# A change to a kernel

A Trainium2 kernel in raw Bass. Each change is traced through the code before it is run; then its result is given, and at the end why.

## The inputs

From the reference program:

~~~python
D_MODEL = 1024
BATCH = 1
SEQ = 2048
DEPTH = 1
DEC_BATCH = 8
DEC_SEQ = 8
PAST_LEN = 4096
PAGE_SIZE = 128
SSM_WIDTH = D_MODEL // 2
SSM_GROUP = 16
N_SSM_GROUPS = SSM_WIDTH // SSM_GROUP
SSM_STATE = 64
ATTN_WIDTH = D_MODEL - SSM_WIDTH
HEAD_DIM = 64
N_HEADS = ATTN_WIDTH // HEAD_DIM
N_KV_HEADS = 2
GQA = N_HEADS // N_KV_HEADS
KV_WIDTH = N_KV_HEADS * HEAD_DIM
IN_WIDTH = SSM_WIDTH + ATTN_WIDTH + 2 * KV_WIDTH
WINDOW = 128
BLOCK = 128
NUM_BUCKETS = 32
MAX_DISTANCE = 128
N_EXPERT_GROUPS = 4
EXPERTS_PER_GROUP = 4
N_EXPERTS = N_EXPERT_GROUPS * EXPERTS_PER_GROUP
TOP_K = 2
D_EXPERT = 256
N_MOD = 6
EPS = 1e-6
NEG_INF = -1e30
kernel_name = "hymba_s5_swa_sink_hmoe_decode_step"
~~~

The reference program's inputs, by name, type and shape:

~~~text
x_prompt: float32 [1, 2048, 1024]
x_sample: float32 [8, 8, 1024]
cache_k: float32 [1, 8, 128, 2, 64]
cache_v: float32 [1, 8, 128, 2, 64]
state_ssm_re: float32 [1, 8, 32, 64]
state_ssm_im: float32 [1, 8, 32, 64]
c_prompt: float32 [1, 1024]
c_sample: float32 [8, 1024]
rel_bias_table: float32 [32, 8]
w_ada: float32 [1, 1024, 6144]
b_ada: float32 [1, 6144]
g_pre_mix: float32 [1, 1024]
g_post_mix: float32 [1, 1024]
g_pre_ffn: float32 [1, 1024]
g_post_ffn: float32 [1, 1024]
w_in: float32 [1, 1024, 1280]
ssm_lam_re: float32 [1, 32, 64]
ssm_lam_im: float32 [1, 32, 64]
ssm_log_dt: float32 [1, 32]
ssm_b_re: float32 [1, 32, 64, 16]
ssm_b_im: float32 [1, 32, 64, 16]
ssm_c_re: float32 [1, 32, 16, 64]
ssm_c_im: float32 [1, 32, 16, 64]
ssm_d: float32 [1, 512]
w_glu: float32 [1, 512, 512]
b_glu: float32 [1, 512]
attn_sinks: float32 [1, 8]
g_ssm_out: float32 [1, 512]
g_attn_out: float32 [1, 512]
w_out: float32 [1, 1024, 1024]
w_group_router: float32 [1, 1024, 4]
b_group_router: float32 [1, 4]
w_expert_router: float32 [1, 1024, 4, 4]
b_expert_router: float32 [1, 4, 4]
w_exp_gate: float32 [1, 16, 1024, 256]
w_exp_up: float32 [1, 16, 1024, 256]
w_exp_down: float32 [1, 16, 256, 1024]
~~~

## The kernel

This version passes the check below. Parts that the changes do not touch are left out, as marked.

~~~python
import math
from contextlib import ExitStack
import numpy as np
import concourse.bass as bass
from concourse import mybir
F32 = mybir.dt.float32
F32R = mybir.dt.float32r
BF16 = mybir.dt.bfloat16
I32 = mybir.dt.int32
U32 = mybir.dt.uint32
ALU = mybir.AluOpType
ACT = mybir.ActivationFunctionType
AX = mybir.AxisListType
P = 128
D = 1024
KD = D // P
SEQ = 2048
DB, DT = 8, 8
NS = DB * DT
NPT = SEQ // P
NT = NPT + 1
TOK = NT * P
SW = 512
# ... lines 24 to 26 left out
HD = 64
NG, GC, NST = 32, 16, 64
L = 8
NCH = SEQ // L
WIN = 128
NBUCKET = 32
NH, NKV, GQ = 8, 2, 4
NE, EPG, NEG_ = 16, 4, 4
# ... lines 35 to 37 left out
class Semaphores:
    def __init__(self, nc):
        self.nc, self.held = nc, []
    def __enter__(self):
        return self
    def get(self, name):
        self.held.append(self.nc.alloc_semaphore(name=name))
# ... lines 45 to 51 left out
class Stage:
    def __init__(self, nc, top, tag):
        self.nc, self.top, self.tag, self.stack = nc, top, tag, ExitStack()
# ... lines 55 to 58 left out
    def sb(self, name, shape, dt=F32):
        return self.stack.enter_context(self.nc.sbuf_tensor(f"{self.tag}_{name}", shape, dt))
    def ps(self, name, shape, dt=F32):
        return self.stack.enter_context(self.nc.psum_tensor(f"{self.tag}_{name}", shape, dt))
    def sem(self, name):
        return self.top.get(f"{self.tag}_{name}")
# ... lines 65 to 78 left out
        self.rc, self.before = (s.stack.enter_context(s.nc.sbuf_tensor(f"route_{n}", [P, w], F32, side="right")) for n, w in (("rc", RCW), ("before", P)))
# ... lines 80 to 85 left out
class Steps:
    def __init__(self, eng, sem):
        self.eng, self.sem, self.base, self.n = eng, sem, 0, 0
# ... lines 89 to 99 left out
def mod_row(T, row, r=0, n=P):
# ... lines 101 to 124 left out
def front(nc, T, top, cT):
    with Stage(nc, top, "fr") as s:
# ... lines 127 to 204 left out
        def _(sp):
# ... lines 206 to 209 left out
            def store(t):
                sp.wait_ge(out_v, t + 3 if t == NPT - 1 else t + 1)
                sp.dma_start(pv[:, t, :], proj[:, (t + 1) % 2, :]).then_inc(stored[(t + 1) % 2], 16)
            def spread(c):
                sp.wait_ge(kq_v, c * 2 + 2)
                if c >= 3:
                    sp.wait_ge(rec_out[c % 3], c // 3 * 16)
                for j in range(0, L, 2):
                    sp.dma_start(*band(c, j)).then_inc(kq_moved[c % 2], 16)
# ... lines 219 to 276 left out
        def _(pool):
# ... lines 278 to 298 left out
            def spread(c):
                pool.wait_ge(kq_v, c * 2 + 2)
                for j in range(1, L, 2):
                    pool.dma_start(*band(c, j)).then_inc(kq_pool[c % 2], 16)
            for c in range(NCK):
# ... lines 304 to 306 left out
                wide = [P, 2, L, GC]
# ... lines 308 to 314 left out
                wide = [P, 2, 16, 16]
# ... lines 316 to 324 left out
        def _(act):
# ... lines 326 to 339 left out
            def move(t):
                act.wait_ge(t_done, t + 2 if t else 1)
                if t:
                    act.wait_ge(squared, t + 2)
                    load_x(t + 2)
                else:
                    act.wait_ge(squared, 1)
                    load_x(1)
                if t >= 2:
                    act.wait_ge(mm_done, (t - 1) * 3)
                for h in range(2):
                    A(hi[:, t % 2, 4 * h:4 * h + 4, :], ps_t[:, h, :].rearrange("p (k n) -> p k n", k=4), ACT.Copy).then_inc(moved_a, 1)
            def move_s():
                act.wait_ge(t_done, 2)
                load_x(2)
                for h in range(2):
                    A(sT[:, 4 * h:4 * h + 4, :], ps_t[:, h, 0:4 * SR].rearrange("p (k n) -> p k n", k=4), ACT.Copy).then_inc(sT_ready, 1)
            def out(t):
# ... lines 358 to 360 left out
                for c, (c0, n) in enumerate(cols):
                    act.wait_ge(mm_done, t * 3 + c + 1)
                    A(proj[:, (t + 1) % 2, c0:c0 + n], ps_m[:, c, 0:n], ACT.Copy, scale=st[:, (t + 1 if t else 0) % 4, 3:4]).then_inc(out_a, 1)
            def out_s():
                act.wait_ge(s_mm, SAMPLE_MM)
                for c, (c0, n) in enumerate(cols):
                    A(proj[0:SR, 0, c0:c0 + n], ps_x[0:SR, c, 0:n], ACT.Copy).then_inc(s_out, 1)
            def bias_row():
                for c, (c0, n) in enumerate(cols):
                    act.wait_ge(s_mm, BIAS_MM + c)
                    A(biasB[:, c0:c0 + n], ps_x[:, c, 0:n], ACT.Copy).then_inc(s_out, 1)
            def tables(c):
                act.wait_ge(kq_mm, c + 1)
                n = R(c % 3, "N")
                A(n[:, :, 0:P], ps_n[:, c % 2], ACT.Copy).then_inc(n_out, 1)
                A(n[:, :, P:], ps_n[:, c % 2, :, 0:NST], ACT.Copy).then_inc(n_out, 1)
                A(R(c % 3, "H0"), h0[:, 0, :, c * 2:c * 2 + 2].rearrange("q b g -> q g b"), ACT.Copy).then_inc(n_out, 1)
# ... lines 378 to 380 left out
                A(kq[:, c % 2], ps_k[0:GC, c % 2], ACT.Copy).then_inc(kq_a, 1)
            act.wait_ge(c_loaded, 48)
            A(c_act, c_in, ACT.Silu).then_inc(c_ready, 1)
            def split(k):
                act.wait_ge(w_in[k], 16)
                A(whi[:, k, :], raw[k], ACT.Copy, scale=gcol[:, k:k + 1]).then_inc(rounded, 1)
# ... lines 387 to 537 left out
        def _(dve):
# ... lines 539 to 550 left out
            def mean(n):
                R = slice(0, NS) if n == 1 else slice(0, P)
                dve.wait_ge(squared, n + 1)
                vec.tensor_scalar(st[R, n % 4, 1:2], st[R, n % 4, 0:1], 1.0 / D, EPS, ALU.mult, ALU.add).then_inc(meaned, 1)
            def invert(n):
                R = slice(0, NS) if n == 1 else slice(0, P)
# ... lines 557 to 569 left out
            def move(t):
                for h in range(2):
                    part = slice(4 * h, 4 * h + 4)
                    dve.wait_ge(moved_a, t * 2 + h + 1)
                    vec.tensor_tensor(lo[:, t % 2, part, :], ps_t[:, h, :].rearrange("p (k n) -> p k n", k=4),
                                      hi[:, t % 2, part, :].bitcast(F32), ALU.subtract).then_inc(moved_v, 1)
# ... lines 576 to 653 left out
            def powers():
# ... lines 655 to 661 left out
                for m in (1, 2, 4):
                    dst, src = slice(m + 1, 2 * m + 1), slice(1, m + 1)
# ... lines 664 to 666 left out
            def power_tables():
                up, down = slice(0, NST), slice(NST, P)
                st_.mark(vec.tensor_copy(PP[up, :, :], pw[up, 0, :, :]))
                st_.mark(vec.tensor_copy(PP[down, :, :], pw[down, 1, :, :]))
                st_.mark(vec.tensor_scalar(QQ[up, :, :], pw[up, 1, :, :], -1.0, None, ALU.mult, ALU.bypass))
# ... lines 672 to 677 left out
            def inputs():
# ... lines 679 to 694 left out
                wide = [P, NG, GC]
                a, b = (t[:, :].rearrange("p (g c) -> p g c", g=NG) for t in (t1, t2))
                cmul(Bb[:, 0], Bb[:, 1], Bm[:, 0], Bm[:, 1], fr.unsqueeze(2).broadcast_to(wide), fi.unsqueeze(2).broadcast_to(wide), a, b)
                wide = [P, DB, NG]
                ts(V("si"), pw[:, 1, L, :], sgn[:, 0:1], -1.0, ALU.mult, ALU.mult)
                tt(hpre, h0[:, 0, :, :], pw[:, 0, L, :].unsqueeze(1).broadcast_to(wide), ALU.mult)
                a = t1[:, 0:DB * NG].rearrange("p (b g) -> p b g", b=DB)
                tt(a, h0[:, 1, :, :], V("si").unsqueeze(1).broadcast_to(wide), ALU.mult)
                tt(hpre, hpre, a, ALU.add)
                dve.sem_inc(singles, 1)
            def turns(levels):
# ... lines 706 to 711 left out
                for m in levels:
                    n = min(m, 15 - m) if m else 1
                    dst, src = slice(m + 1, m + n + 1), slice(1, n + 1)
# ... lines 715 to 734 left out
            def tables(c):
                b, gs = c % 3, slice(c * 2, c * 2 + 2)
# ... lines 737 to 740 left out
                def powers_times(m, p, q, n):
                    wide = [P, 2, n, GC]
                    x_, y_ = (t[:, 0:2 * n * GC].rearrange("p (g t c) -> p g t c", g=2, t=n) for t in (t1, t2))
                    p, q = (a[:, :, gs].rearrange("p t g -> p g t").unsqueeze(3).broadcast_to(wide) for a in (p, q))
                    st_.mark(vec.tensor_tensor(x_, m[:, 0, gs, :].unsqueeze(2).broadcast_to(wide), p, ALU.mult))
                    then(vec.tensor_tensor(y_, m[:, 1, gs, :].unsqueeze(2).broadcast_to(wide), q, ALU.mult))
# ... lines 747 to 754 left out
                wide = [P, 2, 16, 16]
                x_, y_ = (t[:, :].rearrange("p (g a b) -> p g a b", g=2, a=16) for t in (t1, t2))
                big = [Ea[:, r, NG + c * 2:NG + c * 2 + 2, :].unsqueeze(3).broadcast_to(wide) for r in range(2)]
                small = [Ea[:, r, gs, :].unsqueeze(2).broadcast_to(wide) for r in range(2)]
# ... lines 759 to 770 left out
            move(0)
# ... lines 772 to 784 left out
            move(1)
# ... lines 786 to 789 left out
            for t in range(1, NPT):
                if t + 1 < NPT:
                    move(t + 1)
# ... lines 793 to 808 left out
BW = 3 * WIN
RB = NH * BW
def bucket_onehot():
    out = np.zeros((NBUCKET + 1, BW), np.float32)
    half = NBUCKET // 2
    for m in range(BW):
        d = 2 * WIN - 1 - m
        if 0 <= d <= WIN:
            log = math.log(max(d, 1) / half) / math.log(WIN / half)
            out[d if d < half else min(half + int(log * (NBUCKET - half)), NBUCKET - 1), m] = 1.0
        else:
# ... lines 820 to 849 stand in the diff
class AttentionFirst:
    def __init__(self, held):
        sb = held.sb
        self.ident, self.sink, self.bias = sb("ident", [P, P]), sb("sink", [P, NH]), sb("bias", [P, NH, 2 * WIN])
        self.qk = sb("qk", [P, 2, AW + KVW])
        self.arrived, self.kv_stored, self.scan_stored = held.sem("first"), held.sem("kv_stored"), held.sem("scan_stored")
# ... lines 856 to 859 left out
    def load_bias(self, sp, T):
        for h in range(NH):
            sp.dma_start(self.bias[:, h, :], bias_view(T, P, h, 2 * WIN)).then_inc(self.arrived, 16)
# ... lines 863 to 868 left out
    def finish(self, sp):
        sp.wait_ge(self.arrived, (2 + NH) * 16)
        sp.wait_ge(self.kv_stored, 4 * 16)
class ScanResults:
    def __init__(self, s, stored):
        sb = s.sb
        self.fin, self.fins, self.mod = sb("fin", [NG, P]), sb("fins", [P, 2, P]), sb("mod", [P, 2, 512])
        self.u, self.us = sb("u", [P, 2, L, SW]), sb("us", [DB, L, SW])
        self.y, self.ys = sb("y", [P, 2, L, SW]), sb("ys", [DB, L, SW])
        self.stored = stored
    def store_y(self, sp, T, b):
        c = slice(b * SW // 4, (b + 1) * SW // 4)
# ... lines 881 to 888 left out
    def store_rest(self, sp, T):
# ... lines 890 to 893 left out
        for r, part in enumerate(("re", "im")):
            c = slice(r * NST, (r + 1) * NST)
            sp.dma_start(T[f"o_ssm_{part}_prompt"][0, 0], self.fin[:, c]).then_inc(self.stored, 16)
            for n in range(2):
                dst = T[f"o_ssm_{part}_sample"].rearrange("a b g p -> (a b g) p")[n * P:(n + 1) * P, :]
# ... lines 899 to 902 left out
def s5(nc, T, top, cT, first, proj_stored):
    with Stage(nc, top, "s5") as s:
# ... lines 905 to 909 left out
        uT, yT = s.sb("uT", [P, U5, NCH + DB]), s.sb("yT", [P, 2, NCH + DB])
        w1, w2, G = s.sb("w1", [P, 2, NCH]), s.sb("w2", [P, 2, NCH]), s.sb("G", [P, 2, NCH])
        A, B = s.sb("A", [P, 2, NCH + DB]), s.sb("B", [P, 2, NCH])
        r8 = s.sb("r8", [P, NG])
        lastA, lastB, ss = s.sb("lastA", [P, NG]), s.sb("lastB", [P, NG]), s.sb("ss", [P, DB, NG])
        hp = s.sb("hp", [P, DB, NG])
        w, gains = s.sb("w", [P, 2, 2048]), s.sb("gains", [P, 2, 512])
        ps_u, ps_s, ps_w = s.ps("ps_u", [P, 3, P]), s.ps("ps_s", [P, 2, 512]), s.ps("ps_w", [P, 2, 512])
# ... lines 918 to 924 stand in the diff
        last_ready, edges, fin_mm, fin_out, cT_out = (s.sem(n) for n in ("last_ready", "edges", "fin_mm", "fin_out", "cT_out"))
# ... lines 926 to 932 stand in the diff
        CB = SW // 4
        NUNIT = 2 * KD
        def R(q, name):
            a, n = REC[name]
            return rec[:, q, a:a + n]
        def cols(g):
            return slice(g * GC, (g + 1) * GC)
        @blk.sync
        def _(sp):
            def load_rec(g):
# ... lines 943 to 952 stand in the diff
                k, half = n % KD, n // KD
                width = 1024 if half else 2048
                sp.dma_start(w[:, n % 2, 0:width], T["w_ada"][0, k * P:(k + 1) * P, (half + 1) * 2048:(half + 1) * 2048 + width]).then_inc(w_in[n % 2], 16)
# ... lines 956 to 986 stand in the diff
                    first.keep_cache(sp, T, "k" if g == 18 else "v")
                if g == 21:
                    sp.wait_ge(folded, 1)
# ... lines 990 to 997 left out
        def _(act):
            C = nc.scalar.activation
            def gather(g):
# ... lines 1001 to 1008 stand in the diff
                if g >= 2:
                    act.wait_ge(y_done, g - 1)
                act.wait_ge(rec_in[g % U5], g // U5 * 16 + 16)
                C(A[:, g % 2, NCH:], R(g % U5, "H0"), ACT.Copy).then_inc(h_ready, 1)
            def out(g):
                act.wait_ge(y_done, g + 1)
# ... lines 1015 to 1020 stand in the diff
                C(ys[:, :, cols(g)], ps_y[0:DB, 2 * P:3 * P].rearrange("p (j c) -> p j c", j=L), ACT.Copy).then_inc(y_out, 1)
            act.wait_ge(loaded, 2 * 16)
# ... lines 1023 to 1025 left out
            for g in range(NG):
                if g + 3 < NG:
                    gather(g + 3)
                if g + 1 < NG:
                    before(g + 1)
                out(g)
# ... lines 1032 to 1038 stand in the diff
                pe.wait_ge(ug_ready, g * 2 + 2)
                if g:
                    pe.wait_ge(uT_ready, g)
# ... lines 1042 to 1044 left out
            def contribute(g):
# ... lines 1046 to 1051 left out
                nc.tensor.matmul(ps_s[:, g % 2, 0:NCH + DB], rec[:, q, a:a + P], uT[:, q, :], start=True, stop=True)
                nc.tensor.matmul(ps_w[:, g % 2, 0:NCH], rec[:, q, a + NST:a + NST + P], uT[:, q, 0:NCH], start=True, stop=True).then_inc(states, 1)
            def back(g):
# ... lines 1055 to 1060 stand in the diff
                pe.wait_ge(a_ready, g + 1)
                pe.wait_ge(h_ready, g + 1)
# ... lines 1063 to 1069 stand in the diff
            def last_states():
                pe.wait_ge(edges, 1)
                pe.wait_ge(tail_in, 3 * 16)
                nc.tensor.matmul(ps_s[0:NG, 0, 0:P], lastA[:, :], ident[:, :], start=True, stop=False)
                nc.tensor.matmul(ps_s[0:NG, 0, 0:P], lastB[:, :], swap[:, :], start=False, stop=True)
                for n in range(2):
                    last = nc.tensor.transpose(ps_s[:, 0, (n + 1) * P:(n + 2) * P], ss[:, 4 * n:4 * n + 4, :].rearrange("q b g -> q (b g)"), ident[:, :])
# ... lines 1077 to 1084 stand in the diff
                for a in range(4):
                    last = nc.tensor.matmul(ps_f[32 * a:32 * a + 32, 0:width], cT[:, n % KD, :], w[:, n % 2, a * width:(a + 1) * width],
                                            start=(n % KD == 0), stop=(n % KD == KD - 1))
# ... lines 1088 to 1091 left out
            for g in range(NG):
# ... lines 1093 to 1096 left out
                    contribute(g + 2)
                if g == NG - 1:
                    last_states()
                unflip(g)
                if g % 2:
                    modulate(g // 2)
        @blk.gpsimd
        def _(pool):
            nc.gpsimd.memset(mod[:, :, :], 0.0).then_inc(cleared, 1)
            nc.gpsimd.memset(gains[:, :, :], 0.0).then_inc(cleared, 1)
            pool.wait_ge(cleared, 2)
            for n, width in enumerate((512, 256)):
# ... lines 1109 to 1115 left out
            for g in range(NG):
# ... lines 1117 to 1123 left out
                nc.gpsimd.tensor_tensor(lastB[:, g:g + 1], G[:, par, NCH - 1:], sin[:, NCH - 1:], ALU.mult).then_inc(lastb_ready, 1)
                nc.gpsimd.tensor_tensor(B[:, par, 1:], G[:, par, 0:NCH - 1], sin[:, 0:NCH - 1], ALU.mult).then_inc(b_ready, 1)
        @blk.vector
        def _(dve):
# ... lines 1128 to 1134 stand in the diff
                q = g % U5
                dve.wait_ge(flipped, g + 1)
                if g >= U5:
                    dve.wait_ge(y_done, g - U5 + 1)
                vec.tensor_copy(uT[:, q, :], ps_u[:, :, :].rearrange("p i n -> p (i n)")[:, 0:NCH + DB]).then_inc(uT_ready, 1)
            def scan(g):
# ... lines 1141 to 1148 left out
                vec.tensor_tensor(w1[:, par, :], ps_s[:, par, 0:NCH], cos, ALU.mult).then_inc(turned, 1)
                vec.tensor_tensor(w2[:, par, :], ps_w[:, par, 0:NCH], sin, ALU.mult).then_inc(turned, 1)
                vec.tensor_copy(ss[:, :, g:g + 1], ps_s[:, par, NCH:NCH + DB].unsqueeze(2)).then_inc(turned, 1)
# ... lines 1152 to 1154 left out
                vec.tensor_tensor_scan(G[:, par, :], r8[:, g:g + 1].broadcast_to([P, NCH]), w1[:, par, :], 0.0, ALU.mult, ALU.add).then_inc(g_ready, 1)
# ... lines 1156 to 1158 left out
                vec.tensor_tensor(lastA[:, g:g + 1], G[:, par, NCH - 1:], cos[:, NCH - 1:], ALU.mult).then_inc(last_ready, 1)
                vec.tensor_tensor(A[:, par, 1:NCH], G[:, par, 0:NCH - 1], cos[:, 0:NCH - 1], ALU.mult).then_inc(a_ready, 1)
            def modulation(n):
# ... lines 1162 to 1164 left out
                vec.tensor_tensor(mod[:, n, 0:width], ps_f[:, 0:width], mod[:, n, 0:width], ALU.add).then_inc(mod_done, 1)
                dve.wait_ge(mod_done, n + 1)
            for g in range(2):
                turn(g)
            for g in range(NG):
# ... lines 1170 to 1175 stand in the diff
            dve.wait_ge(last_ready, NG)
            dve.wait_ge(turned, 3 * NG)
            dve.wait_ge(lastb_ready, NG)
# ... lines 1179 to 1186 left out
class MixingWeights:
    def __init__(self, held, plan):
        sb = held.sb
        self.w_rt, self.b_rt = sb("w_rt", [P, KD, RG]), sb("b_rt", [P, NR])
        self.b_glu, self.g_s, self.g_a = sb("b_glu", [P, SW]), sb("g_s", [P, SW]), sb("g_a", [P, AW])
        self.mod = sb("mod", [P, 2, 3, D])
        at = -(-held.nc.sbuf_base // 32) * 32
        area = sb("area", [P, 2 * (2 + KD), D], F32R)
        plan.place(held.nc, area, at)
        self.hi, self.lo = area[:, 0:2 + KD, :], area[:, 2 + KD:, :]
        self.glu_hi, self.glu_lo = (a[:, 0:2, :].rearrange("p a (b n) -> p (a b) n", b=2) for a in (self.hi, self.lo))
        self.out_hi, self.out_lo = (a[:, 2:, :] for a in (self.hi, self.lo))
        self.raw = None
        self.even, self.odd, self.rounded, self.rest, self.rows_in, self.smods, self.padded = (
            held.sem(n) for n in ("even", "odd", "rounded", "rest", "rows_in", "smods", "padded"))
    def keep(self, held):
        sb = held.sb
        self.y, self.at, self.z2 = sb("y", [P, 2, SW]), sb("at", [P, 2, AW]), sb("z2", [P, 2, SW])
    def load(self, sp, T):
        by_row = lambda a: a.rearrange("a (k p) n -> p (a k) n", p=P)
        for dst, name in ((self.b_glu, "b_glu"), (self.g_s, "g_ssm_out"), (self.g_a, "g_attn_out")):
            sp.dma_start(dst[:, :], T[name][0, :].partition_broadcast(P)).then_inc(self.rows_in, 16)
        for r in range(3):
            sp.dma_start(self.mod[:, 0, r, :], mod_row(T, 2 + r)).then_inc(self.rows_in, 16)
        sp.dma_start(self.w_rt[:, :, 0:NEG_], by_row(T["w_group_router"])).then_inc(self.rows_in, 16)
        sp.dma_start(self.w_rt[:, :, NEG_:NR], T["w_expert_router"].rearrange("a (k p) g e -> p (a k) (g e)", p=P)).then_inc(self.rows_in, 16)
        sp.dma_start(self.b_rt[:, 0:NEG_], T["b_group_router"][0, :].partition_broadcast(P)).then_inc(self.rows_in, 16)
        sp.dma_start(self.b_rt[:, NEG_:], T["b_expert_router"].rearrange("a g e -> (a g e)").partition_broadcast(P)).then_inc(self.rows_in, 16)
# ... lines 1215 to 1220 left out
    def split(self, nc, pool, T, first, early):
# ... lines 1222 to 1236 left out
        self.load(pool, T)
# ... lines 1238 to 1246 left out
class Staging:
    def __init__(self, s):
        sb = s.sb
        self.raw, self.qkv = sb("raw", [P, 2, D]), sb("s_qkv", [P, AW + 2 * KVW])
        self.kc, self.vc, self.vn = sb("s_kc", [P, DB, KVW]), sb("s_vc", [P, DB, KVW]), sb("s_vn", [DT, DB, KVW])
        self.kT = sb("s_kT", [P, DB, WIN + DT])
        self.width = 2 * D + AW + 2 * KVW + 3 * DB * KVW + DB * (WIN + DT)
def attention(nc, T, top, mw, first, early, staging):
# ... lines 1255 to 1257 left out
    with Stage(nc, top, "at") as s:
        ident, bias, sink, qk = first.ident, first.bias, first.sink, first.qk
        mw.raw = staging.raw
        s.sb("passing", [P, staging.width - 3 * 2 * SW])
        nsink, v = s.sb("nsink", [P, NH]), s.sb("v", [P, NPT, KVW])
        qT, kT = s.sb("qT", [P, 2, GQ, P]), s.sb("kT", [P, SEQ])
        sc, pT = s.sb("sc", [P, 2, NH, 2 * WIN]), s.sb("pT", [P, 2, NH, P])
        mx, nm, ds = s.sb("mx", [P, 2, NH]), s.sb("nm", [P, 2, NH]), s.sb("ds", [P, 2, NH])
        sm, es, rd = s.sb("sm", [P, 2, NH]), s.sb("es", [P, 2, NH]), s.sb("rd", [P, 2, NH])
        o, oT = s.sb("o", [P, 2, AW]), s.sb("oT", [P, AW])
        s_bias, s_hsel, s_sink_c = s.sb("s_bias", [P, NKV, KEYS]), s.sb("s_hsel", [NH, NKV, P]), s.sb("s_sink_c", [NH, 1])
        s_sink, s_nsink = s.sb("s_sink", [P, NB]), s.sb("s_nsink", [P, NB])
        s_qkv, s_kc, s_vc, s_vn = staging.qkv, staging.kc, staging.vc, staging.vn
        s_qT, s_kT = first.spare[:, :, :].rearrange("p b (g t) -> p b g t", g=GQ), staging.kT
# ... lines 1272 to 1290 left out
        def _(sp):
            def load(t):
                sp.wait_ge(k_flipped, PLACE[t - 2] + 1)
                sp.dma_start(qk[:, t % 2, :], pv[:, t, 0:AW + KVW]).then_inc(tile_in[t % 2], 16)
            def store(p):
                sp.wait_ge(o_out, p + 1)
                if ORDER[p] == "S":
                    sp.dma_start(T["attn_s"], s_o).then_inc(s_stored, 16)
                else:
                    t = ORDER[p]
                    sp.dma_start(av[:, t, :], o[:, t % 2, :]).then_inc(tile_out[t % 2], 16)
            sp.dma_start(v[:, :, :], pv[:, 0:NPT, AW + KVW:]).then_inc(v_in, 16)
            load(2)
# ... lines 1304 to 1312 left out
            load(3)
            sp.dma_start(s_kc[:, :, :], T["cache_k"].rearrange("a b w h d -> w (a b) (h d)")).then_inc(s_loaded, 16)
            sp.dma_start(s_vc[:, :, :], T["cache_v"].rearrange("a b w h d -> w (a b) (h d)")).then_inc(s_loaded, 16)
            sp.wait_ge(s_biases, NH * 16)
            for n in range(1, 4):
                sp.dma_start(s_bias[n * G4:(n + 1) * G4, :, :], s_bias[0:G4, :, :]).then_inc(s_copied, 16)
            for p in range(LASTP + 1):
                if ORDER[p] != "S" and ORDER[p] + 4 < NPT:
                    load(ORDER[p] + 4)
                store(p)
# ... lines 1323 to 1338 left out
        def _(act):
            A = nc.scalar.activation
            def queries(p):
                act.wait_ge(q_flipped, p + 1)
                if ORDER[p] == "S":
                    A(s_qT[:, :, :, :].rearrange("p b g t -> p g b t"), ps_q[:, 0:GQ * NS].rearrange("p (g b t) -> p g b t", g=GQ, b=DB), ACT.Copy, scale=HD ** -0.5)
                    A(s_kT[:, :, WIN:], ps_q[:, GQ * NS:(GQ + 1) * NS].rearrange("p (b t) -> p b t", b=DB), ACT.Copy)
                    for n in range(2):
                        last = A(s_sink[:, n * NKV:(n + 1) * NKV], ps_q[:, (GQ + 1) * NS:(GQ + 1) * NS + NKV], ACT.Copy)
                    last.then_inc(q_moved, 1)
                else:
                    A(qT[:, ORDER[p] % 2, :, :].rearrange("p g n -> p (g n)"), ps_q[:, :], ACT.Copy, scale=HD ** -0.5).then_inc(q_moved, 1)
            def sums(p):
                if ORDER[p] != "S":
                    act.wait_ge(summed, DONE[p])
                    A(oT[:, :], ps_o[:, :], ACT.Copy).then_inc(o_moved, 1)
            def exps(p, half, kv):
                act.wait_ge(negated, 2 * p + half + 1)
                if ORDER[p] == "S":
                    for n in (2 * half + kv,):
                        last = A(s_sc[:, n, :], s_sc[:, n, :], ACT.Exp, bias=nm[:, p % 2, n:n + 1], accum_out=sm[:, p % 2, n:n + 1])
                else:
                    k0 = WIN * blocks_of(ORDER[p])[0]
                    for h in HEADS[half][2 * kv:2 * kv + 2]:
                        last = A(sc[:, p % 2, h, k0:], sc[:, p % 2, h, k0:], ACT.Exp, bias=nm[:, p % 2, h:h + 1], accum_out=sm[:, p % 2, h:h + 1])
# ... lines 1364 to 1368 left out
            def probs(p, half):
                act.wait_ge(turned, 2 * p + half + 1)
                if ORDER[p] == "S":
                    n = 2 * half
                    A(s_pn[:, n, :], ps_t[0:DT, 0, P:2 * P], ACT.Copy)
                    A(s_pc[:, n, :], ps_t[:, 0, 0:P], ACT.Copy).then_inc(pt_a, 1)
                else:
                    b0, h = blocks_of(ORDER[p])[0], HEADS[half][0]
                    A(pT[:, b0:, h:h + 2, :], ps_t[:, 0, :].rearrange("p (h k n) -> p k h n", h=2, k=2)[:, b0:, :, :], ACT.Copy).then_inc(pt_a, 1)
# ... lines 1378 to 1409 left out
        def _(dve):
# ... lines 1411 to 1418 left out
            def maxima(p, half):
                dve.wait_ge(scored, 2 * p + half + 1)
                if ORDER[p] == "S":
# ... lines 1422 to 1425 left out
                    c, n_sink = slice(2 * half, 2 * half + 2), s_nsink
# ... lines 1427 to 1434 left out
                else:
                    k0 = WIN * blocks_of(ORDER[p])[0]
                    for h in HEADS[half]:
                        at = h % 2 * 2 * WIN
                        last = vec.tensor_tensor_reduce(out=sc[:, p % 2, h, k0:], in0=ps_s[:, h // 2, at + k0:at + 2 * WIN], in1=bias[:, h, k0:], scale=1.0,
# ... lines 1440 to 1445 left out
                if half:
                    n, from_ = (NB, s_sink) if ORDER[p] == "S" else (NH, sink)
# ... lines 1448 to 1512 left out
        def _(pe):
# ... lines 1514 to 1544 left out
            def scores(p, half):
# ... lines 1546 to 1550 left out
                if ORDER[p] == "S":
                    for b in range(4 * half, 4 * half + 4):
                        for kv in range(NKV):
                            rows, r0 = slice(kv * HD, (kv + 1) * HD), b % 4 * G4
                            last = nc.tensor.matmul(ps_s[r0:r0 + G4, 2 * kv + half, 0:KEYS], s_qT[rows, b, :, :].rearrange("p g t -> p (g t)"), s_kT[rows, b, :],
                                                    start=True, stop=True)
                else:
                    t = ORDER[p]
                    k0 = WIN * blocks_of(t)[0]
                    for g in range(2):
                        for kv in range(NKV):
                            rows, h = slice(kv * HD, (kv + 1) * HD), kv * GQ + 2 * half + g
# ... lines 1563 to 1583 left out
            def attend(p, half):
# ... lines 1585 to 1588 left out
                if ORDER[p] == "S":
                    bank, batches = (ps_o, ps_q)[half], slice(4 * half, 4 * half + 4)
# ... lines 1591 to 1639 left out
def mixing(nc, T, top, m, lg, plan, ident):
    with Stage(nc, top, "mx") as s:
# ... lines 1642 to 1657 left out
        S = {n: s.sem(n) for n in names}
# ... lines 1659 to 1661 left out
        class Tile:
            def __init__(self, i, k):
                self.t, self.par, self.q = i * 2 + k, k % 2, i + k // 2
                self.last = isinstance(i, int) and self.t == LAST
            def sem(self, name):
                return S[f"{name}_{'odd' if self.par else 'even'}"]
# ... lines 1668 to 1682 left out
        def _(sp):
            def load_ya(u):
                sp.wait_ge(S["hc_ready"], u.t - 1)
                if u.last:
                    sp.wait_ge(S["spread"], 2 * NH * 16)
                    for h in range(2):
                        rows = slice(h * NS, (h + 1) * NS)
                        sp.dma_start(y[rows, u.par, :], T["y"][SEQ:SEQ + NS, :]).then_inc(u.sem("in"), 16)
                        sp.dma_start(at[rows, u.par, :], T["attn"][SEQ:SEQ + NS, :]).then_inc(u.sem("in"), 16)
# ... lines 1692 to 1703 left out
            def store(u):
                sp.wait_ge(S["hn_ready"], u.t + 1)
                sp.dma_start(x2v[:, bass.ds(u.t, 1), :], x[:, u.par, :].unsqueeze(1)).then_inc(u.sem("stx"), 16)
                sp.dma_start(hnv[:, bass.ds(u.t, 1), :], hn[:, u.par, :].unsqueeze(1)).then_inc(u.sem("sth"), 16)
# ... lines 1708 to 1728 left out
            for b in range(2):
                for h in range(NH):
                    row, c = SEQ + b * 4 * DT, h * HD
                    src = T["attn_s"].rearrange("(b g t) c -> b g t c", b=4, g=GQ)[:, h % GQ, :, (b * NKV + h // GQ) * HD:(b * NKV + h // GQ + 1) * HD]
                    sp.dma_start(T["attn"][row:row + 4 * DT, c:c + HD].rearrange("(b t) d -> b t d", b=4), src).then_inc(S["spread"], 16)
# ... lines 1734 to 1743 left out
        def _(pool):
            nc.gpsimd.memset(half[:, :], -0.5).then_inc(S["halved"], 1)
            pool.wait_ge(S["halved"], 1)
            def power(u, src, col, n, scales, part, ready):
# ... lines 1748 to 1750 left out
                for m, c in enumerate(scales):
                    last = nc.gpsimd.tensor_scalar(a[:, col + m:col + m + 1], a[:, col + m:col + m + 1], c, EPS, ALU.mult, ALU.add)
                    last.then_inc(S[part], 1)
                pool.wait_ge(S[part], u.t * len(scales) + len(scales))
# ... lines 1755 to 1769 left out
        def _(act):
# ... lines 1771 to 1789 left out
            def move(u, dst, flipped, moved):
                act.wait_ge(S[flipped], u.t + 1)
                A(dst[:, 0:4, :], ps_t[:, 0, :].rearrange("p (k n) -> p k n", k=4), ACT.Copy).then_inc(S[moved], 1)
            def round_z(u, hi=zT[:, :, :]):
                act.wait_ge(S["z_flipped"], u.t + 1)
                A(hi, ps_z[:, :].rearrange("p (k n) -> p k n", k=4), ACT.Copy).then_inc(S["z_hi"], 1)
            def parts(u):
                act.wait_ge(S["routed"], u.t + 1)
                A(lT[:, :], ps_g[:, 0:P], ACT.Copy).then_inc(S["part_moved"], 1)
            def round_h(u):
                act.wait_ge(S["h_flipped"], u.t + 1)
                for h in range(2):
                    A(hT[:, 4 * h:4 * h + 4, :], ps_t[:, h, :].rearrange("p (k n) -> p k n", k=4), ACT.Copy).then_inc(S["h_moved_a"], 1)
# ... lines 1803 to 1838 left out
            A(hnT[:, 0:4, :], ps_t[:, 0, :].rearrange("p (k n) -> p k n", k=4), ACT.Copy).then_inc(S["n_moved_a"], 1)
            parts(Tile(0, LAST))
        @blk.vector
        def _(dve):
# ... lines 1843 to 1853 left out
            def move_h(u):
                for h in range(2):
                    part = slice(4 * h, 4 * h + 4)
# ... lines 1857 to 1891 left out
            def move(u, dst, flipped, moved):
                dve.wait_ge(S[flipped], u.t + 1)
                vec.tensor_copy(dst[:, 4:8, :], ps_t[:, 1, :].rearrange("p (k n) -> p k n", k=4)).then_inc(S[moved], 1)
# ... lines 1895 to 2024 left out
NTILE = (PAIRS + NE * (P - 1)) // P
# ... lines 2026 to 2051 left out
def moe(nc, T, top, lg, plan_in):
    E16 = [P, NT, NE]
    with Stage(nc, top, "ex") as s:
        rc, before = plan_in.rc, plan_in.before
# ... lines 2056 to 2068 left out
        rowf, none, rows, to = s.sb("rowf", [P, NTILE]), s.sb("none", [P, NTILE]), s.sb("rows", [P, NTILE], U32), s.sb("to", [P, NTILE], U32)
# ... lines 2070 to 2097 left out
        ps_gain, ps_f = (a[:, :, :].rearrange("p n d -> p (n d)") for a in (ps_t, ps_h))
# ... lines 2099 to 2101 left out
        S = {n: s.sem(n) for n in names}
# ... lines 2103 to 2121 left out
        sem = lambda name, par: S[f"{name}_{'odd' if par else 'even'}"]
# ... lines 2123 to 2127 left out
        def _(sp):
# ... lines 2129 to 2209 left out
            sp.wait_ge(S["y_out"], NT * 16)
        @blk.gpsimd
        def _(pool):
# ... lines 2213 to 2230 left out
            def gather(t):
                pool.indirect_dma_start(x[:, t % U, :], None, T["hn2"], bass.IndirectOffsetOnAxis(rows[:, t:t + 1], 0)).then_inc(S["x", t % U], 16)
            def store(t):
                pool.wait_ge(S["o_out_a"], t * 2 + 4)
                if t:
                    pool.wait_ge(sem("st", (t - 1) % 2), ((t - 1) // 2 + 2) * 16)
                pool.indirect_dma_start(T["acc"], bass.IndirectOffsetOnAxis(to[:, t:t + 1], 0), o[:, t % 2, :], None, compute_op=ALU.add).then_inc(sem("st", t % 2), 16)
# ... lines 2238 to 2259 left out
        def _(act):
# ... lines 2261 to 2266 left out
            def move_x(t):
                act.wait_ge(S["x_flipped"], t + 1)
                for h in range(2):
                    A(xT[:, 4 * h:4 * h + 4, :], ps_t[:, h, :].rearrange("p (k n) -> p k n", k=4), ACT.Copy).then_inc(S["x_moved_a"], 1)
            def round_w(t, par, parts, slot):
                for c in parts:
                    A(w_hi[:, par, c * PW:(c + 1) * PW], wgu[:, bass.ds(slot * (KD * 2 * DE) + c * PW, PW)], ACT.Copy).then_inc(S["w_rounded"], 1)
# ... lines 2274 to 2279 left out
            def move_a(t):
                act.wait_ge(S["a_flipped"], t + 1)
                A(a_hi[:, :, :], ps_a[:, 0:2 * P].rearrange("p (k n) -> p k n", k=2), ACT.Copy, scale=0.5).then_inc(S["a_moved"], 1)
            def round_d(t, n, q, slot):
                act.wait_ge(S["d", n], q * 16 + 16)
                for k in range(2):
                    A(wd_hi[:, k, :], wd[:, bass.ds(slot * (2 * D) + k * D, D)], ACT.Copy).then_inc(S["d_rounded"], 1)
            def slot_of(t):
                return act.value_load(plan[0:1, 2, bass.ds(t, 1)], min_val=0, max_val=NSL - 1)
            def out(t, par, q):
                act.wait_ge(S["d_done"], t + NSL + 1)
                act.wait_ge(sem("st", par), q * 16 + 16)
                for c in range(2):
                    A(o[:, par, c * 512:(c + 1) * 512], ps_o[:, c * 512:(c + 1) * 512], ACT.Copy).then_inc(S["o_out_a"], 1)
# ... lines 2294 to 2298 left out
            for n in range(2):
# ... lines 2300 to 2304 left out
                A(Tq[:, half(n), 0, :], hits[n], ACT.Copy, scale=C["q"]).then_inc(S["numbered"], 1)
# ... lines 2306 to 2344 left out
            A(ps_gain, G2[:, 0, :], ACT.Copy).then_inc(S["gain_moved"], 1)
            def root(t):
# ... lines 2347 to 2350 left out
                A(norm[R, t, 1:2], norm[R, t, 0:1], ACT.Sqrt, scale=1.0 / D, bias=eps[R, :]).then_inc(S["rooted"], 1)
            def store_y(t):
# ... lines 2353 to 2357 left out
                act.dma_start(dst, f_of(t)[rows_of(t), :]).then_inc(S["y_out"], 16)
# ... lines 2359 to 2365 left out
        def _(dve):
# ... lines 2367 to 2375 left out
            wide = [P, NT, NEG_, EPG]
# ... lines 2377 to 2402 left out
            vec.tensor_tensor(A[:, :, :], OH[:, 0, :, :], OH[:, 1, :, :], ALU.add).then_inc(S["hot"], 1)
# ... lines 2404 to 2448 left out
            vec.tensor_scalar(rows[:, :], rowf[:, :], -1.0, 0.0, ALU.add, ALU.max).then_inc(S["rows_ready"], 1)
# ... lines 2450 to 2465 left out
            def move_x(t):
                for h in range(2):
                    part = slice(4 * h, 4 * h + 4)
# ... lines 2469 to 2516 left out
            def finish(t):
# ... lines 2518 to 2525 left out
                vec.scalar_tensor_tensor(ps_f[R, :], f_of(t)[R, :], norm[R, t, 2:3], gain, ALU.mult, ALU.mult).then_inc(S["g_ready"], 1)
# ... lines 2527 to 2529 left out
                vec.tensor_tensor(f_of(t)[R, :], ps_f[R, :], x2_of(t)[R, :], ALU.add).then_inc(S["y_ready"], 1)
# ... lines 2531 to 2537 left out
        def _(pe):
            pe.sem_inc(S["d_done"], NSL)
            pe.wait_ge(S["hot"], 1)
# ... lines 2541 to 2619 left out
        T[name] = nc.dram_tensor(f"scratch_{name}", shape, dt).ap()
# ... lines 2621 to 2653 left out
    arrays, T = {}, {}
# ... lines 2655 to 2657 left out
        T[name] = nc.dram_tensor(f"in_{name}_dram", a.shape, mybir.dt.from_np(a.dtype), kind="ExternalInput").ap()
# ... lines 2659 to 2663 left out
~~~

## The check

Each version is built for the chip and then run in the instruction-level simulator with its race detector on. The run must end, and the outputs must be finite and agree with the reference within bounds. A version can fail by a data race, a semaphore race, a deadlock, NaN or inf, wrong values, a read of memory that it has not written, or a refusal by the build. The simulator fills memory that was never written with NaN and refuses most reads of bytes that still belong to an earlier tile. The race detector takes semaphore waits and drains, with what follows from them, as order. Queue order serves between TensorE's matmuls and transposes, except in the row-tile case below; on another engine it does not order a compute instruction's write after an earlier compute instruction's read, whatever the distance. It also counts as data races, when nothing orders them, two engines on one PSUM bank and 32-partition quadrant, reads included; two matmuls from different row tiles of one tiling mode into one bank and quadrant; and two Pool instructions in which different Q7 cores both read or both write the same 16 partitions, the cores being counted from each operand's start partition. A wait on an engine's compute instruction covers its earlier compute instructions. Most reads of SBUF or PSUM bytes last written under another tensor's name are refused, padding included.

## Change 1, to the kernel above

~~~diff
--- before.py
+++ after.py
@@ -820,30 +820,38 @@
             out[NBUCKET, m] = 1.0
     return out
 class AttentionBias:
-    def __init__(self, s, banks):
+    FIRST = 2
+    def __init__(self, s, bank):
         self.tab, self.wide, self.hot = s.sb("tab", [NBUCKET + 1, NH]), s.sb("wide", [NBUCKET + 1, NH, P]), s.sb("hot", [NBUCKET + 1, BW])
-        self.rows, self.banks = s.sb("rows", [P, NH, BW]), banks
-        self.loaded, self.masked, self.widened, self.done, self.moved = (s.sem(n) for n in ("tab_loaded", "masked", "widened", "bias_done", "bias_moved"))
+        self.rows, self.bank = s.sb("rows", [P, NH, BW]), bank
+        self.loaded, self.masked, self.widened, self.moved = (s.sem(n) for n in ("tab_loaded", "masked", "widened", "bias_moved"))
     def load(self, sp, T):
         sp.dma_start(self.tab[0:NBUCKET, :], T["rel_bias_table"]).then_inc(self.loaded, 16)
         sp.dma_start(self.hot[:, :], T["onehot"]).then_inc(self.loaded, 16)
     def store(self, sp, T, stored):
-        sp.wait_ge(self.moved, NH)
+        sp.wait_ge(self.moved, 2 * NH)
         sp.dma_start(T["bias_rows"], self.rows[:, :, :].rearrange("p h m -> p (h m)")).then_inc(stored, 16)
-    def widen_and_move(self, nc, dve):
+    def widen(self, nc, dve):
         nc.vector.memset(self.tab[NBUCKET:NBUCKET + 1, :], MASKED).then_inc(self.masked, 1)
         dve.wait_ge(self.loaded, 32)
         dve.wait_ge(self.masked, 1)
         nc.vector.tensor_copy(self.wide[:, :, :], self.tab[:, :].unsqueeze(2).broadcast_to([NBUCKET + 1, NH, P])).then_inc(self.widened, 1)
-        for h in range(NH):
-            dve.wait_ge(self.done, h + 1)
-            nc.vector.tensor_copy(self.rows[:, h, :], self.banks[h % 2][:, 0:BW]).then_inc(self.moved, 1)
-    def spread(self, nc, pe):
-        pe.wait_ge(self.widened, 1)
-        for h in range(NH):
-            if h >= 2:
-                pe.wait_ge(self.moved, h - 1)
-            nc.tensor.matmul(self.banks[h % 2][:, 0:BW], self.wide[:, h, :], self.hot[:, :], start=True, stop=True).then_inc(self.done, 1)
+    def part(self, g):
+        n = g - self.FIRST
+        return (n // 2, slice(n % 2 * BW // 2, (n % 2 + 1) * BW // 2)) if 0 <= n < 2 * NH else None
+    def spread(self, nc, pe, g):
+        n = g - self.FIRST
+        if n == 0:
+            pe.wait_ge(self.widened, 1)
+        if 1 <= n <= 2 * NH:
+            pe.wait_ge(self.moved, n)
+        if self.part(g):
+            h, c = self.part(g)
+            nc.tensor.matmul(self.bank[:, NCH + DB:NCH + DB + BW // 2], self.wide[:, h, :], self.hot[:, c], start=True, stop=True)
+    def move(self, nc, g):
+        if self.part(g):
+            h, c = self.part(g)
+            nc.scalar.activation(self.rows[:, h, c], self.bank[:, NCH + DB:NCH + DB + BW // 2], ACT.Copy).then_inc(self.moved, 1)
 def bias_view(T, rows, head, keys):
     flat = T["bias_rows"].rearrange("p m -> (p m)")[P - 1:P - 1 + rows * (RB - 1)]
     return flat.rearrange("(q m) -> q m", m=RB - 1)[:, head * BW:head * BW + keys]
@@ -918,7 +926,7 @@
         ps_v, ps_y, ps_f = s.ps("ps_v", [P, 512]), s.ps("ps_y", [P, 512]), s.ps("ps_f", [P, 512])
         loaded, tail_in, bias_out = s.sem("loaded"), s.sem("tail_in"), s.sem("bias_out")
         rec_in = [s.sem(f"rec{q}") for q in range(U5)]
-        u_in = [s.sem(f"u_in{q}") for q in range(4)]
+        u_first, u_rest = s.sem("u_first"), s.sem("u_rest")
         ug_ready, flipped, uT_ready = s.sem("ug_ready"), s.sem("flipped"), s.sem("uT_ready")
         states, y_done, yT_ready, y_flipped, y_out = (s.sem(n) for n in ("states", "y_done", "yT_ready", "y_flipped", "y_out"))
         turned, added, g_ready, a_ready, b_ready, h_ready = (s.sem(n) for n in ("turned", "added", "g_ready", "a_ready", "b_ready", "h_ready"))
@@ -926,7 +934,7 @@
         edges0, lastb_ready = s.sem("edges0"), s.sem("lastb_ready")
         w_in, mod_mm, mod_done, cleared, consts, folded = (
             [s.sem("w0"), s.sem("w1")], s.sem("mod_mm"), s.sem("mod_done"), s.sem("cleared"), s.sem("consts"), s.sem("folded"))
-        bias = AttentionBias(s, (ps_f, ps_y))
+        bias = AttentionBias(s, ps_v)
         blk = s.block()
         up = T["proj"][0:SEQ, 0:SW].rearrange("(i p j) c -> p i j c", i=2, j=L)
         usv = T["proj"][SEQ:SEQ + NS, 0:SW].rearrange("(b j) c -> b j c", j=L)
@@ -943,10 +951,9 @@
                 if g >= U5:
                     sp.wait_ge(y_done, g - U5 + 1)
                 sp.dma_start(rec[:, g % U5, :], T["rec"][g]).then_inc(rec_in[g % U5], 16)
-            def load_u(b):
-                c = slice(b * CB, (b + 1) * CB)
+            def load_u_rest():
                 for i in range(2):
-                    sp.dma_start(u[:, i, :, c], up[:, i, :, c]).then_inc(u_in[b], 16)
+                    sp.dma_start(u[:, i, :, CB:], up[:, i, :, CB:]).then_inc(u_rest, 16)
             def load_w(n):
                 if n >= 2:
                     sp.wait_ge(mod_mm, n - 1)
@@ -956,31 +963,30 @@
             def store_y(b):
                 sp.wait_ge(y_out, (b + 1) * 8)
                 res.store_y(sp, T, b)
-            bias.load(sp, T)
+            sp.dma_start(u[:, 0, :, 0:CB], up[:, 0, :, 0:CB]).then_inc(u_first, 16)
             sp.dma_start(ident[:, :], T["ident"]).then_inc(loaded, 16)
-            sp.dma_start(u[:, 0, :, 0:CB], up[:, 0, :, 0:CB]).then_inc(u_in[0], 16)
             sp.dma_start(us[:, :, :], usv).then_inc(loaded, 16)
             sp.wait_ge(proj_stored, (NT // 2 + 1) * 16)
-            sp.dma_start(u[:, 1, :, 0:CB], up[:, 1, :, 0:CB]).then_inc(u_in[0], 16)
+            sp.dma_start(u[:, 1, :, 0:CB], up[:, 1, :, 0:CB]).then_inc(u_first, 16)
             load_rec(0)
             load_rec(1)
             sp.dma_start(r8[:, :], T["r8"]).then_inc(tail_in, 16)
             sp.dma_start(hp[:, :, :].rearrange("q b g -> q (b g)"), T["hpre"]).then_inc(tail_in, 16)
             sp.dma_start(swap[:, :], T["swap"]).then_inc(tail_in, 16)
             load_rec(2)
+            bias.load(sp, T)
             load_rec(3)
             load_w(0)
-            load_u(1)
+            load_u_rest()
             load_w(1)
-            bias.store(sp, T, bias_out)
             sp.dma_start(T["cT"], cT[:, :, :].rearrange("p k n -> p (k n)")).then_inc(cT_out, 16)
             for g in range(U5, NG):
                 load_rec(g)
-                if g == 6 or g == 11:
-                    load_u(2 + (g == 11))
                 if g % 2 and g // 2 < NUNIT:
                     load_w(g // 2)
-                if g == 14:
+                if g == 22:
+                    bias.store(sp, T, bias_out)
+                if g == 25:
                     sp.wait_ge(bias_out, 16)
                     first.load_bias(sp, T)
                 if g == 18 or g == 22:
@@ -1001,8 +1007,10 @@
                 q = g % U5
                 if g >= U5:
                     act.wait_ge(flipped, g - U5 + 1)
-                if g % 8 == 0:
-                    act.wait_ge(u_in[g // 8], 32)
+                if g == 0:
+                    act.wait_ge(u_first, 32)
+                if g == 8:
+                    act.wait_ge(u_rest, 32)
                 C(ug[:, q, 0:2, :].rearrange("p i (j c) -> p i j c", j=L), u[:, :, :, cols(g)], ACT.Copy).then_inc(ug_ready, 1)
                 C(ug[0:DB, q, 2, :].rearrange("p (j c) -> p j c", j=L), us[:, :, cols(g)], ACT.Copy).then_inc(ug_ready, 1)
             def before(g):
@@ -1015,6 +1023,7 @@
                 if g >= 2:
                     act.wait_ge(y_flipped, g - 1)
                 C(yT[:, g % 2, :], ps_v[:, 0:NCH + DB], ACT.Copy).then_inc(yT_ready, 1)
+                bias.move(nc, g)
             def spread(g):
                 act.wait_ge(y_flipped, g + 1)
                 C(y[:, :, :, cols(g)], ps_y[:, 0:2 * P].rearrange("p (i j c) -> p i j c", i=2, j=L), ACT.Copy)
@@ -1032,7 +1041,6 @@
                 spread(g)
         @blk.tensor
         def _(pe):
-            bias.spread(nc, pe)
             pe.wait_ge(loaded, 2 * 16)
             def flip(g):
                 q = g % U5
@@ -1055,6 +1063,7 @@
                 q, par = g % U5, g % 2
                 if g:
                     pe.wait_ge(yT_ready, g)
+                bias.spread(nc, pe, g)
                 nc.tensor.matmul(ps_v[:, 0:NCH + DB], R(q, "T"), uT[:, q, :], start=True, stop=False)
                 pe.wait_ge(b_ready, g + 1)
                 nc.tensor.matmul(ps_v[:, 0:NCH], R(q, "MS"), B[:, par, :], start=False, stop=False)
@@ -1063,7 +1072,8 @@
                 nc.tensor.matmul(ps_v[:, 0:NCH + DB], R(q, "M"), A[:, par, :], start=False, stop=True).then_inc(y_done, 1)
             def unflip(g):
                 pe.wait_ge(yT_ready, g + 1)
-                pe.wait_ge(*((y_out, g) if g else (bias.moved, NH)))
+                if g:
+                    pe.wait_ge(y_out, g)
                 for i in range(2):
                     nc.tensor.transpose(ps_y[:, i * P:(i + 1) * P], yT[:, g % 2, i * P:(i + 1) * P], ident[:, :])
                 nc.tensor.transpose(ps_y[0:DB, 2 * P:3 * P], yT[:, g % 2, NCH:], ident[:, :]).then_inc(y_flipped, 1)
@@ -1077,8 +1087,6 @@
                 last.then_inc(fin_mm, 1)
             def modulate(n):
                 pe.wait_ge(w_in[n % 2], n // 2 * 16 + 16)
-                if n == 0:
-                    pe.wait_ge(bias.moved, NH)
                 if n == KD:
                     pe.wait_ge(mod_done, 1)
                 width = 512 if n < KD else 256
@@ -1128,7 +1136,6 @@
             vec = nc.vector
             vec.memset(A[:, :, 0:1], 0.0)
             vec.memset(B[:, :, 0:1], 0.0).then_inc(edges0, 1)
-            bias.widen_and_move(nc, dve)
             dve.wait_ge(edges0, 1)
             dve.wait_ge(loaded, 2 * 16)
             def turn(g):
@@ -1170,6 +1177,8 @@
                 scan(g)
                 if g + 2 < NG:
                     turn(g + 2)
+                if g == 0:
+                    bias.widen(nc, dve)
                 if g == 17:
                     modulation(0)
                     vec.tensor_tensor(mod[0:64, 0, :], mod[0:64, 0, :], gains[0:64, 0, :], ALU.mult).then_inc(folded, 1)
~~~

### Trace

1. Hunks in order.
   - AttentionBias now takes one bank. `done` is dropped. The matmul is split into 16 half-head parts of 192 columns, placed at column NCH + DB. ACT moves each part, and `store` waits for 2 * NH.
   - `u_in[4]` becomes `u_first` and `u_rest`.
   - The bank passed is `ps_v` instead of (`ps_f`, `ps_y`).
   - `load_u` becomes `load_u_rest`, covering columns CB onward.
   - SP order: first u DMA at the front, `bias.load` after `load_rec(2)`, `bias.store` at g = 22, `load_bias` at g = 25.
   - ACT gather waits at g = 0 and g = 8; `out` calls `bias.move`.
   - PE drops the initial spread and calls it inside `back`; `unflip(0)` and `modulate(0)` lose their `bias.moved` waits.
   - DVE calls `widen` after `turn(2)` in trip 0.

2. Bank geometry. NCH = 2048 / 8 = 256 and DB = 8, so y uses columns 0:264. BW = 384, so a part is 192 columns at 264:456. `ps_v` is [P, 512] fp32, one 2 KiB bank, and 456 is within 512. The slices are 0:192 for even n and 192:384 for odd n. With n = 0..15, h runs 0..7, so `rows` is filled over all [8, 384] before the store reads it.

3. Does `start=True` twice in one bank lose a sum? In `back(2)` the bias matmul starts and stops on 264:456. Then T starts on 0:264, and MS and M add with `start=False`. The Trainium skill's PSUM page says that a first matmul clears the bank's bits, not its data. T clears the bits, the bias data stays, and T sets the bits of 0:264 for MS and M. The bias matmul precedes T, so it never clears bits inside the y group. No sum is lost.

4. Operands: lhsT `wide[:, h, :]` is [33, 128], rhs `hot[:, c]` is [33, 192], output [128, 192], all fp32. The move is an ACT fp32 PSUM read into SBUF. All are legal. K = 33 beside K = 128: these are not two row tiles of one tiling mode, and both begin at row 0, so the queue order of TensorE serves for the bank.

5. Bank sharing between PE and ACT.
   - Trip g = 2: n = 0; PE waits `yT_ready` 2, then `widened` 1, and writes. ACT `out(2)` waits `y_done` 3, an increment on the M matmul, which follows the bias matmul. It copies yT and then moves part 0 (`moved` = 1).
   - Trip g = 3: could PE write `ps_v` while ACT still reads 264:456? `yT_ready` 3 comes before the move, so it would not cover it. The next line does: n = 1, `pe.wait_ge(self.moved, 1)`.
   - Trip g = 10: n = 8, waits `moved` 8, part (4, 0:192).
   - Trip g = 17: n = 15, waits 15, part (7, 192:384), `moved` becomes 16.
   - Trip g = 18: n = 16, `1 <= n <= 2 * NH` holds, waits 16, no part. Later trips have no move to guard. The bank is ordered throughout.

6. Who writes the bias inputs? `hot` and `tab[0:32]` come by DMA, both on `loaded`, total 32. `tab[32]` comes from the memset on `masked`. DVE waits for both, copies, and increments `widened`. PE's wait for `widened` follows DVE's wait on `loaded`, so `hot` is covered transitively. Later parts sit behind the same PE wait.

7. Can `widened` hang? DVE reaches `widen` after `scan(0)` and `turn(2)`. SP reaches `bias.load` after `load_rec(2)`, with only the earlier `proj_stored` wait in front; the three record loads take no `y_done` wait because `load_rec` waits only if `g >= U5`, and the loop over `range(U5, NG)` starts after loads 0..3. PE's `back(2)` needs DVE's `scan(2)` anyway through `a_ready` 3, and `scan(2)` follows `widen` on DVE. PE's flips up to `turn(2)` were needed before `scan(1)` already. No cycle.

8. Removed waits. `unflip(0)` writes `ps_y`, formerly used by bias; the bias no longer touches it, so nothing remains to guard. `modulate(0)` writes `ps_f`, likewise free. Did the removed waits also give PE the DVE memsets of A and B column 0? A: `a_ready` is on a later DVE instruction and covers the memset. B: `b_ready` comes from Pool, whose input G comes from DVE's scan after its own `edges0` wait. Pool's wait lines are left out. `back` additionally waits `a_ready` only before M, whereas MS reads B earlier. However, MS needs uT, and `contribute` writes `ps_s` that DVE's scan consumes. The old `unflip(0)` wait stood after `back(0)`, so it never guarded this first MS. PE's initial `widened` wait did lie after the memsets; the remaining evidence is `uT_ready`, a DVE increment after `dve.wait_ge(edges0, 1)`. PE must have uT of group 0 before T, and an engine wait covers earlier DVE instructions. Closed.

9. The u loads. CB = 128, and groups 0..7 read columns 0:128. `u_first` gets two increments of 16, waited as 32 at g = 0. `load_u_rest` writes 128:512 for i = 0 and 1, waited as 32 at g = 8, with groups 16 and 24 behind the same ACT wait. The write is disjoint from the reads of groups 0..7. SP issues it before the loop with no wait on y in front. The i = 0 load moves only ahead of DMAs that carried no waits, so no ordering is lost.

10. SP late trips. At g = 22 `bias.store` waits `moved` 16, which needs ACT `out(17)`, dependent on records no later than 17, already issued. The DMA increments `bias_out` by 16, and at g = 25 SP waits 16 before reading `bias_rows`. `arrived` still receives NH increments of 16 before `finish`. `moved` is raised by ACT only, so no other increment can meet the waits.

11. DVE neighbours: `widen` touches only tab and wide, which no neighbouring scan or turn uses, and its read of tab has the `masked` wait. The ACT neighbours of the move write yT and y, not `rows`.

12. Weighing: the riskiest access is ACT's read of `ps_v[:, 264:456]` after `yT_ready` has released PE. It is closed by `pe.wait_ge(self.moved, n)` running through g = 18. Step 8 leans on unprinted lines only for Pool's own wait. No fault remains, so a pass is forecast.

Verdict before the run: it passes the check (chance of passing: 90 in 100).

### Result

The version passed the check. It also gave the right result on a Trainium2 chip.

## Why change 1 passed

A near version failed with a data race:

~~~text
PsumBankConflict: PSUM bank conflict (core 0): PE WRITE(s5_ps_w) and the earlier DVE READ(s5_ps_w) both use PSUM bank 4, partitions 0-31, and nothing orders them: the earlier instruction is DVE instruction #471 and engine PE is only synchronized with DVE instructions through #469.
Prior Instruction I-5043 : DVE TensorTensor out=[dt.float32@s5_w2_set+256:[[512, 128], [1, 256]]] in=[dt.float32@s5_ps_w_set+512:[[1024, 128], [1, 256]], dt.float32@s5_rec_set+1960:[[4448, 128], [1, 256]]] op=AluOpType.mult  update:S[s5_turned]++1
[cut]
~~~

From that version to this one (the hunks that bear on the fault; 2 others are left out):

~~~diff
--- before.py
+++ after.py
@@ -836,14 +837,20 @@
         dve.wait_ge(self.masked, 1)
         nc.vector.tensor_copy(self.wide[:, :, :], self.tab[:, :].unsqueeze(2).broadcast_to([NBUCKET + 1, NH, P])).then_inc(self.widened, 1)
-    def move(self, nc, dve, h):
-        dve.wait_ge(self.done, h + 1)
-        nc.vector.tensor_copy(self.rows[:, h, :].rearrange("p (n m) -> p n m", n=2), self.spare).then_inc(self.moved, 1)
-    def spread(self, nc, pe, h):
-        pe.wait_ge(self.widened, 1)
-        if h:
-            pe.wait_ge(self.moved, h)
-        for n in range(2):
-            last = nc.tensor.matmul(self.spare[:, n, :], self.wide[:, h, :], self.hot[:, n * BW // 2:(n + 1) * BW // 2], start=True, stop=True)
-        last.then_inc(self.done, 1)
+    def part(self, g):
+        n = g - self.FIRST
+        return (n // 2, slice(n % 2 * BW // 2, (n % 2 + 1) * BW // 2)) if 0 <= n < 2 * NH else None
+    def spread(self, nc, pe, g):
+        n = g - self.FIRST
+        if n == 0:
+            pe.wait_ge(self.widened, 1)
+        if 1 <= n <= 2 * NH:
+            pe.wait_ge(self.moved, n)
+        if self.part(g):
+            h, c = self.part(g)
+            nc.tensor.matmul(self.bank[:, NCH + DB:NCH + DB + BW // 2], self.wide[:, h, :], self.hot[:, c], start=True, stop=True)
+    def move(self, nc, g):
+        if self.part(g):
+            h, c = self.part(g)
+            nc.scalar.activation(self.rows[:, h, c], self.bank[:, NCH + DB:NCH + DB + BW // 2], ACT.Copy).then_inc(self.moved, 1)
 def bias_view(T, rows, head, keys):
     flat = T["bias_rows"].rearrange("p m -> (p m)")[P - 1:P - 1 + rows * (RB - 1)]
@@ -928,5 +935,5 @@
         w_in, mod_mm, mod_done, cleared, consts, folded = (
             [s.sem("w0"), s.sem("w1")], s.sem("mod_mm"), s.sem("mod_done"), s.sem("cleared"), s.sem("consts"), s.sem("folded"))
-        bias = AttentionBias(s, ps_w[:, :, NCH:NCH + BW // 2])
+        bias = AttentionBias(s, ps_v)
         blk = s.block()
         up = T["proj"][0:SEQ, 0:SW].rearrange("(i p j) c -> p i j c", i=2, j=L)
@@ -1017,4 +1024,5 @@
                     act.wait_ge(y_flipped, g - 1)
                 C(yT[:, g % 2, :], ps_v[:, 0:NCH + DB], ACT.Copy).then_inc(yT_ready, 1)
+                bias.move(nc, g)
             def spread(g):
                 act.wait_ge(y_flipped, g + 1)
@@ -1056,4 +1064,5 @@
                 if g:
                     pe.wait_ge(yT_ready, g)
+                bias.spread(nc, pe, g)
                 nc.tensor.matmul(ps_v[:, 0:NCH + DB], R(q, "T"), uT[:, q, :], start=True, stop=False)
                 pe.wait_ge(b_ready, g + 1)
@@ -1100,6 +1109,4 @@
                 if g % 2:
                     modulate(g // 2)
-                elif g // 2 < NH:
-                    bias.spread(nc, pe, g // 2)
         @blk.gpsimd
         def _(pool):
@@ -1173,6 +1180,4 @@
                 if g == 0:
                     bias.widen(nc, dve)
-                elif g % 2 and g // 2 < NH:
-                    bias.move(nc, dve, g // 2)
                 if g == 17:
                     modulation(0)
~~~

The riskiest place is `ps_v`, whose bank now holds the y group (columns 0:264) and a bias part (264:456). PE writes it and ACT reads it twice: the copy to `yT`, which increments `yT_ready`, then the `rows` copy, which increments `moved`. `yT_ready` alone would release PE before the second read. `pe.wait_ge(self.moved, n)`, running up to n = 2 * NH at g = 18, orders that read before PE's next write. In the other direction, the bias matmul precedes M on PE, and M's `y_done` gates ACT's `out(g)`.

The near version put the bias in `ps_w[:, :, NCH:NCH + BW // 2]`, in both banks that `scan` reads on DVE. Its `spread` waited only for `widened` and `moved`, and neither covers the newest `scan` read. The message names that read, instruction #471 (the multiply into `s5_w2`), with PE synchronized only through #469. The printed part cuts off the PE instruction; it is likely a bias matmul from `elif g // 2 < NH`. The disjoint columns did not help: the check counts bank and quadrant, as the Trainium skill's PSUM page also advises. The passing version removes those writes from `ps_w` and uses a bank whose readers PE waits for.

The trace in hindsight. Step 5 decided it, with `moved` traced through g = 2, 3, 10, 17 and 18; step 3 closed the accumulation question. Step 8 is false in "MS needs uT": that matmul reads `R(q, "MS")` and `B[:, par, :]`; T is the one that reads `uT`. Its closure still stands, because T precedes MS and PE waits for `uT_ready` in `flip(1)`, after DVE's `edges0` wait. Step 10 is false in "dependent on records no later than 17": before `out(17)` ACT runs `before(18)`, which waits for the record of group 18. Its conclusion stands, because SP has issued every record through 22 before `bias.store`. Steps 8 and 11 lean on left-out Pool and `scan` lines, and steps 7 and 8 on PE's partly unprinted loop, so step 12 is wrong that step 8 leans on unprinted lines only for Pool's wait. The pass settles those doubts for the checker, and the separate chip run gave the right result.

To carry over. When a scratch matmul moves into unused columns of a live PSUM bank, list every other engine's read or write of that bank, not only of those columns, and find the PE wait that covers the last such access before each new write. Also check that the scratch group's `start=True` does not fall inside another group's accumulation in that bank.
